# A change to a kernel

A Trainium2 kernel in Tile. Each change is traced through the code before it is run; then its result is given, and at the end why.

## The inputs

From the reference program:

~~~python
D_MODEL = 2048
BATCH = 1
SEQ = 256
DEPTH = 2
N_A_LAYERS = DEPTH // 2
N_B_LAYERS = DEPTH - N_A_LAYERS
RMS_EPS = 1e-6
ROPE_BASE = 10000.0
RET_HEADS = 8
RET_QK_DIM = D_MODEL // RET_HEADS
RET_V_DIM = 2 * D_MODEL // RET_HEADS
RET_CHUNK = 128
MLA_HEADS = D_MODEL // 128
MLA_NOPE_DIM = 128
MLA_ROPE_DIM = 64
MLA_V_DIM = 128
MLA_KV_RANK = 512
MLA_Q_RANK = 3 * MLA_KV_RANK
ATTN_BLOCK = 128
D_FF = 4 * D_MODEL
kernel_name = "yoco_retention_mla_hybrid"
_drawn_inputs = setup_inputs
def setup_inputs(seed: int = 0) -> dict:
    key = jax.random.key(seed)
    ks = jax.random.split(key, 24)
    f32 = jnp.float32
    out_gain = (2.0 * DEPTH) ** -0.5
    def w(k, shape, fan_in, gain=1.0):
        return jax.random.normal(k, shape, f32) * (gain * fan_in ** -0.5)
    def g(k, shape):
        return 1.0 + 0.02 * jax.random.normal(k, shape, f32)
    nA, nB = N_A_LAYERS, N_B_LAYERS
    ret_in_width = 2 * RET_HEADS * RET_QK_DIM + 2 * RET_HEADS * RET_V_DIM
    x = jax.random.normal(ks[0], (BATCH, SEQ, D_MODEL), f32)
    offset = jax.random.randint(ks[1], (BATCH, 1), 0, 1024, dtype=jnp.int32)
    positions = offset + jnp.arange(SEQ, dtype=jnp.int32)[None, :]
    return {
        "x": x,
        "positions": positions,
        "norm_mix": g(ks[2], (DEPTH, D_MODEL)),
        "norm_mlp": g(ks[3], (DEPTH, D_MODEL)),
        "ret_w_in": w(ks[4], (nA, D_MODEL, ret_in_width), D_MODEL),
        "ret_w_out": w(ks[5], (nA, RET_HEADS * RET_V_DIM, D_MODEL), RET_HEADS * RET_V_DIM, out_gain),
        "kv_norm_in": g(ks[6], (D_MODEL,)),
        "mla_w_kv_down": w(ks[7], (D_MODEL, MLA_KV_RANK + MLA_ROPE_DIM), D_MODEL),
        "mla_kv_norm": g(ks[8], (MLA_KV_RANK,)),
        "mla_w_kv_up": w(ks[9], (MLA_KV_RANK, MLA_HEADS * (MLA_NOPE_DIM + MLA_V_DIM)), MLA_KV_RANK),
        "mla_k_nope_norm": g(ks[10], (MLA_NOPE_DIM,)),
        "mla_k_pe_norm": g(ks[11], (MLA_ROPE_DIM,)),
        "mla_w_dq": w(ks[12], (nB, D_MODEL, MLA_Q_RANK), D_MODEL),
        "mla_q_norm": g(ks[13], (nB, MLA_Q_RANK)),
        "mla_w_uq": w(ks[14], (nB, MLA_Q_RANK, MLA_HEADS * (MLA_NOPE_DIM + MLA_ROPE_DIM)), MLA_Q_RANK),
        "mla_q_nope_norm": g(ks[15], (nB, MLA_NOPE_DIM)),
        "mla_q_pe_norm": g(ks[16], (nB, MLA_ROPE_DIM)),
        "mla_w_o": w(ks[17], (nB, MLA_HEADS * MLA_V_DIM, D_MODEL), MLA_HEADS * MLA_V_DIM, out_gain),
        "mlp_w1": w(ks[18], (DEPTH, D_MODEL, D_FF), D_MODEL),
        "mlp_w2": w(ks[19], (DEPTH, D_FF, D_MODEL), D_FF, out_gain),
    }
def setup_inputs(seed=0):
    import zlib
    import numpy as np
    out = dict(_drawn_inputs(seed))
    spreads = {}
    factors = {'norm_mix': 4.4,
     'norm_mlp': 3.551,
     'kv_norm_in': 8.0,
     'mla_kv_norm': 8.0,
     'mla_k_nope_norm': 8.0,
     'mla_k_pe_norm': 8.0,
     'mla_q_norm': 8.0,
     'mla_q_nope_norm': 8.0,
     'mla_q_pe_norm': 8.0}
    for name, (base, spread) in spreads.items():
        noise = np.random.default_rng([zlib.crc32(name.encode()), seed]).standard_normal(out[name].shape)
        drawn = base * np.exp(spread * noise) if base else spread * noise
        out[name] = jnp.asarray(drawn.astype(out[name].dtype))
    for name, factor in factors.items():
        out[name] = (out[name] * factor).astype(out[name].dtype)
    return out
~~~

## The kernel

This version passes the check below. Parts that the changes do not touch are left out, as marked.

~~~python
import itertools
import math
from contextlib import ExitStack
import numpy as np
import concourse.bass as bass
import concourse.tile as tile
from concourse import mybir
from concourse._compat import with_exitstack
F32 = mybir.dt.float32
F32R = mybir.dt.float32r
BF16 = mybir.dt.bfloat16
I32 = mybir.dt.int32
AF = mybir.ActivationFunctionType
ALU = mybir.AluOpType
AX = mybir.AxisListType
PSUM = bass.MemoryType.PSUM
P = 128
NT = 2
class Pairs:
    def __init__(self, tiles, sums, kinds):
        self.tiles, self.sums, self.kinds = tiles, sums, kinds
    def __len__(self):
        n = 0
        while n < len(self.tiles) and (n not in self.kinds or self.sums[n] is not None):
            n += 1
        return n
    def __getitem__(self, i):
        return self.tiles[i], self.sums[i]
S = NT * P
D = 2048
KD = D // P
NB = 4
EPS = 1e-6
RH, RDK, RDV = 8, 256, 512
NOPE, ROPE, MV, KVR, QR = 128, 64, 128, 512, 1536
KV_NBS, Q_NB = (320, 256), 384
GROUPS = (4, 4, 4, 4)
THREE, FOUR, HEAD = (3, 5, 7), (1, 3, 5, 7), (2, 4, 6, 7)
PI = math.pi
G_MIX0, G_MLP0, G_KV, G_MIX1, G_MLP1 = 0, 16, 32, 48, 64
G_CKV, G_CQ, G_KN, G_QN, G_ALL = 80, 84, 96, 97, 98
C_INVR, C_INVM, C_MASK, C_ID, C_ALL = 0, 128, 160, 544, 672
MAGIC = 1.5 * 2.0**23
MAGIC_HI = 1.5 * 2.0**35
def _pi_parts():
    two_pi = 2 * PI
    c1 = round(two_pi * 2**9) / 2**9
    c2 = round((two_pi - c1) * 2**23) / 2**23
    return c1, c2, two_pi - c1 - c2
@with_exitstack
def yoco(ctx: ExitStack, tc: tile.TileContext, a):
    nc = tc.nc
    pool = ctx.enter_context(tc.tile_pool(name="sb", bufs=1))
    psum = ctx.enter_context(tc.tile_pool(name="ps", bufs=1, space=PSUM))
    def f2k(shape, name, dtype=F32):
        return pool.tile([P, *shape], dtype, tag="f2k", bufs=14, name=name)
    def small(w, name):
        return pool.tile([P, w], F32, tag="small", bufs=36, name=name)
    def shaped(t, shape):
        v = t[:, : math.prod(shape)]
        return v.rearrange("p (a b) -> p a b", a=shape[0]) if len(shape) == 2 else v
    def bank(tag, shape, name):
        t = psum.tile([P, 512], F32, tag=tag, bufs=4 if tag == "acc" else 2, name=name)
        return shaped(t, shape)
    def two_banks(name):
        return psum.tile([P, 2, 512], F32, tag="at", bufs=1, name=name)
    def act_tile(name, dtype=F32R):
        return pool.tile([P, 2, 2, S], dtype, tag="act", bufs=24, name=name)
    queue = []
    clock, count = [0], itertools.count()
    def later(n, fn):
        queue.append((clock[0] + n, next(count), fn))
    def run_first():
        i = min(range(len(queue)), key=lambda i: queue[i][:2])
        due, _, fn = queue.pop(i)
        fn()
    def tick():
        clock[0] += 1
        while queue and min(q[0] for q in queue) <= clock[0]:
            run_first()
    def need(items, n):
        while len(items) < n:
            run_first()
    gains = pool.tile([P, G_ALL], F32, name="gains")
    cst = pool.tile([P, C_ALL], F32, name="cst")
    pos_i = pool.tile([P, NT], I32, name="pos_i")
    gpe = pool.tile([P, 2 * ROPE], F32, name="gpe")
# ... lines 88 to 90 left out
    neg_half = pool.tile([P, 16], F32, name="neg_half")
# ... lines 92 to 94 left out
    dram = ctx.enter_context(tc.tile_pool(name="dr", bufs=1, space=bass.MemoryType.DRAM))
    x_home = [[dram.tile([P, 512], F32, name=f"xh_{t}_{b}") for b in range(NB)] for t in range(NT)]
    x = [[None] * NB for t in range(NT)]
    def x_tiles(name):
        def bring(b):
            both = act_tile(f"x_{name}{b}", F32)
            for t in range(NT):
                x[t][b] = both[:, t].rearrange("p i s -> p (i s)")
                nc.gpsimd.dma_start(x[t][b], x_home[t][b])
        for b in range(NB):
            later(2 * b, lambda b=b: bring(b))
    def to_home(c, p):
        for j in range(2):
            for t in range(NT):
                for part in c[t][j]:
                    nc.gpsimd.dma_start(x_home[t][2 * p + j], part, accum_op=ALU.add)
    def into_x(done, c, p):
        for j in range(2):
            later(2 * j, lambda j=j: done(2 * p + j, [c[t][j] for t in range(NT)]))
    def gain(col):
        return gains[:, col : col + 1]
    def rstd(total, n, w, name):
        m = small(w, f"{name}_m")
        nc.gpsimd.tensor_scalar(m, total, 1.0 / n, EPS, op0=ALU.mult, op1=ALU.add)
        r = small(w, f"{name}_r")
        nc.gpsimd.tensor_tensor(r, m, neg_half[:, :w], op=ALU.pow)
        return r
    def rstds(total, sizes, name):
        w = total.free_size()
        m, r = small(w, f"{name}_m"), small(w, f"{name}_r")
        view = m.rearrange("p (t i h) -> p t i h", t=NT, i=len(sizes))
        for i, n in enumerate(sizes):
            nc.vector.tensor_scalar(view[:, :, i], total[:, :, i], 1.0 / n, EPS, op0=ALU.mult, op1=ALU.add)
        nc.gpsimd.tensor_tensor(r, m, neg_half[:, :w], op=ALU.pow)
        return r.rearrange("p (t i h) -> p t i h", t=NT, i=len(sizes))
    def square_sum(src, acc, name):
        junk = pool.tile([P, 512], BF16, tag="junk", bufs=1, name=f"{name}_sq")
        nc.scalar.activation(junk[:, : src.free_size()], src, AF.Square, accum_out=acc)
    def split(h, l, src, scale=None):
        if scale is None:
            nc.scalar.copy(h, src)
            nc.vector.tensor_tensor(l, src, h.bitcast(F32), op=ALU.subtract)
        else:
            nc.scalar.activation(h, src, AF.Copy, scale=scale)
            nc.vector.scalar_tensor_tensor(
                l, src, scale, h.bitcast(F32), op0=ALU.mult, op1=ALU.subtract
            )
    def split_act(v, src, scales=(None, None)):
        if scales == (None, None):
            split(v[:, :, 0], v[:, :, 1], src)
        else:
            for j in range(2):
                split(v[:, j, 0], v[:, j, 1], src[:, j], scales[j])
    def transposed(srcs, name):
        tp = bank("tp", [2, S], name)
        for j in range(2):
            for t in range(NT):
                nc.tensor.transpose(tp[:, j, t * P : (t + 1) * P], srcs(t, j), ident)
        return tp
    def stream(w, chunk, cols, name, use, done=None, before=None):
        raw = pool.tile([P, 2048], F32, tag="raw", bufs=4, name=f"{name}_raw")
# ... lines 156 to 158 left out
        for half in range(2):
            wh = pool.tile([P, 1024], F32R, tag="wh", bufs=5, name=f"{name}_wh{half}")
            wl = pool.tile([P, 1024], F32R, tag="wl", bufs=5, name=f"{name}_wl{half}")
# ... lines 162 to 177 left out
        tick()
    def piece(w, chunk, acc, act, g, nk, nb, name, before=None, done=None):
        if before is None:
            need(act, 2 * g + 2)
        def use(half, wh, wl):
            for j in range(2):
                k = g * 4 + half * 2 + j
                rh, rl = (v[:, j * nb : (j + 1) * nb] for v in (wh, wl))
                for t in range(NT):
                    ah, al = (act[k // 2][:, j, i, t * P : (t + 1) * P] for i in range(2))
                    nc.tensor.matmul(acc[t], ah, rh, start=k == 0, stop=False)
                    nc.tensor.matmul(acc[t], ah, rl, start=False, stop=False)
                    nc.tensor.matmul(acc[t], al, rh, start=False, stop=k == nk - 1)
        stream(
            w, chunk, 4 * nb, f"{name}{g}", use, done and (lambda: done(acc)),
            before and (lambda half: before(2 * g + half)),
        )
    def gemm_t(w, chunk0, act, nk, name, done):
        acc = accs(512, name)
        n = nk // 8
# ... lines 198 to 205 left out
                        def low():
                            nc.tensor.matmul(acc[f][:, 0:S], wl[:, cols], a[:, 0], start=False, stop=False)
# ... lines 208 to 215 left out
    def quad(w, chunk, x, mm, name):
        raw = pool.tile([P, 2048], F32, tag="raw", bufs=4, name=f"{name}_raw")
        nc.sync.dma_start(raw, w[chunk])
        v, more = x
        def a(t, k):
            return [v[:, k, i, t * P : (t + 1) * P] for i in range(2)]
        def s(n):
            return [more[:, n // 2, i, n % 2 * P : (n % 2 + 1) * P] for i in range(2)]
        b = raw.rearrange("p (i n) -> p i n", i=4)
        def parts(src, part):
            n = src.free_size() // 512
            wh, wl = (
                pool.tile([P, 2, 512], F32R, tag=f"w{i}", bufs=5, name=f"{name}_w{i}{part}")[:, :n] for i in "hl"
            )
            split(wh, wl, src)
            return [[i[:, j] for i in (wh, wl)] for j in range(n)]
# ... lines 232 to 257 left out
        mm("c21", a(1, 1), u4)
    def gemm_pair(w, chunk0, act, kinds, name, done):
        made = {}
        total, count = {}, {}
        for seven in kinds:
            for key in ("c11", "c12", "c21"):
                total[key] = total.get(key, 0) + (1 if seven else 2)
            for key in ("p1", "p5", "p6", "p7") if seven else ("c22", "c22"):
                total[key] = total.get(key, 0) + 1
        def get(key):
            if key not in made:
                if key in ("p6", "p7"):
                    both = two_banks(f"{name}_p67")
                    made["p6"], made["p7"] = both[:, 0], both[:, 1]
                else:
                    made[key] = bank("tp" if key[0] == "p" else "acc", [512], f"{name}_{key}")
            return made[key]
        def mm(key, lhs, rhs):
            dst, n = get(key), count.get(key, 0)
            count[key] = n + 1
            (ah, al), (bh, bl) = lhs, rhs
            nc.tensor.matmul(dst, ah, bh, start=n == 0, stop=False)
            nc.tensor.matmul(dst, ah, bl, start=False, stop=False)
            nc.tensor.matmul(dst, al, bh, start=False, stop=n == total[key] - 1)
        for i in range(len(kinds)):
            need(act, i + 1)
            v, more = act[i]
            quad(w, chunk0 + i, (v, more if kinds[i] else None), mm, f"{name}{i}")
            if i == len(kinds) - 1:
                queue.append((clock[0] + 1, -1, lambda: pair_out(made, name, done)))
            tick()
    def pair_out(c, name, done):
        o = {}
        for key in ("c22", "c12", "c11", "c21", "p1", "p5"):
            o[key] = f2k([512], f"{name}_{key}")
            nc.scalar.copy(o[key], c[key])
        v, u = (f2k([512], f"{name}_{i}") for i in "vu")
        nc.vector.tensor_tensor(v, c["p6"], o["p1"], op=ALU.add)
        nc.vector.tensor_tensor(u, c["p7"], v, op=ALU.add)
        def rest():
            nc.vector.tensor_tensor(v, o["p5"], v, op=ALU.subtract)
            nc.vector.tensor_tensor(o["p5"], o["p5"], u, op=ALU.subtract)
            done([[(o["c11"], o["p1"]), (o["c12"], v)], [(o["c21"], u), (o["c22"], o["p5"])]])
        later(1, rest)
    def summed(c):
        for row in c:
            for block in row:
                nc.vector.tensor_tensor(block[0], block[0], block[1], op=ALU.add)
        return [[block[0] for block in row] for row in c]
    def with_sums(blocks, name):
        blocks = blocks.rearrange("p j (t n) -> p (j t) n", t=NT)
        sums = f2k([4, P], f"{name}_sum")
        nc.vector.tensor_tensor(sums[:, 0:2], blocks[:, 0:2], blocks[:, 1:4:2], op=ALU.subtract)
        nc.vector.tensor_tensor(sums[:, 2], sums[:, 1], blocks[:, 0], op=ALU.subtract)
        nc.vector.tensor_tensor(sums[:, 3], blocks[:, 2], sums[:, 2], op=ALU.add)
        more = act_tile(f"{name}_more")
        split_act(more, sums.rearrange("p (j t) n -> p j (t n)", j=2))
        return more
    def accs(nb, name):
        return [bank("acc", [nb], f"{name}_acc{t}") for t in range(NT)]
    def gemm(w, chunk0, act, nk, nb, name, done, before=None):
        acc = accs(nb, name)
        n = nk // 4
        for g in range(n - 1):
            piece(w, chunk0 + g, acc, act, g, nk, nb, name, before)
        last_piece(w, chunk0, acc, act, nk, nb, name, done, before)
    def last_piece(w, chunk0, acc, act, nk, nb, name, done, before=None):
        g = nk // 4 - 1
        piece(w, chunk0 + g, acc, act, g, nk, nb, name, before, done)
    def gemm_blocks(w, chunk_of, act, nk, name, done):
        n = nk // 4
        first = [accs(512, f"{name}{b}") for b in range(2)]
        for b in range(2):
            for g in range(n - 1):
                piece(w, chunk_of(b) + g, first[b], act, g, nk, 512, f"{name}{b}")
        for b in range(2):
            last_piece(w, chunk_of(b), first[b], act, nk, 512, f"{name}{b}", lambda acc, b=b: done(b, acc))
        for b in range(2, NB):
            gemm(w, chunk_of(b), act, nk, 512, f"{name}{b}", lambda acc, b=b: done(b, acc))
    def x_block_t(blocks, b, g0s, outs, name, sums):
        for k2 in range(2):
            tp = transposed(
                lambda t, j: blocks[t][:, (2 * k2 + j) * P : (2 * k2 + j + 1) * P], f"{name}_tp{b}{k2}"
            )
            for g0, out in zip(g0s, outs):
                scales = [gain(g0 + b * 4 + k2 * 2 + j) for j in range(2)]
                v = act_tile(f"{name}{g0}_{b}{k2}")
                if not sums:
                    split_act(v, tp, scales)
                    out.append(v)
                elif 2 * b + k2 in FOUR:
                    u = f2k([2, S], f"{name}u_{b}{k2}")
                    for j in range(2):
                        nc.scalar.activation(u[:, j], tp[:, j], AF.Copy, scale=scales[j])
                    split_act(v, u)
                    out.append((v, with_sums(u, f"{name}{b}{k2}")))
                else:
                    split_act(v, tp, scales)
                    out.append((v, None))
    def x_rstd(ss, name):
        r = []
        for t in range(NT):
            tot = small(1, f"{name}_tot{t}")
            nc.vector.reduce_sum(tot, ss[t], axis=AX.X)
            r.append(rstd(tot, D, 1, f"{name}{t}"))
        return r
    def add_to_x(acc, b, ss, name):
        for t in range(NT):
            for part in acc[t] if isinstance(acc[t], tuple) else (acc[t],):
                nc.vector.tensor_tensor(x[t][b], part, x[t][b], op=ALU.add)
            if ss is not None:
                square_sum(x[t][b], ss[t][:, b : b + 1], f"{name}_{t}{b}")
    def into_next(ss, g0s, outs, r, name, sums=False):
        def done(b, acc):
            add_to_x(acc, b, ss, name)
            blocks = [x[t][b] for t in range(NT)]
            for t in range(NT):
                nc.gpsimd.dma_start(x_home[t][b], blocks[t])
            later(1, lambda: x_block_t(blocks, b, g0s, outs, name, sums))
            if b == NB - 1:
                r.extend(x_rstd(ss, name))
        return done
    c1, c2, c3 = _pi_parts()
    pos_f = pool.tile([P, NT], F32, name="pos_f")
    def sincos(inv, w, name, pos_f=pos_f):
        n = NT * w
        def f2k(shape, name):
            return shaped(act_tile(name, F32).rearrange("p j i s -> p (j i s)"), shape)
# ... lines 386 to 390 left out
        for i in range(2):
            nc.gpsimd.tensor_scalar(k[:, i], flat, 1 / (2 * PI), 0.25 * i, op0=ALU.mult, op1=ALU.add)
        nc.gpsimd.tensor_scalar(k, k, MAGIC, -MAGIC, op0=ALU.add, op1=ALU.add)
        kh = f2k([2, n], f"{name}_kh")
        nc.gpsimd.tensor_scalar(kh, k, MAGIC_HI, -MAGIC_HI, op0=ALU.add, op1=ALU.add)
        kl = f2k([2, n], f"{name}_kl")
        nc.gpsimd.tensor_tensor(kl, k, kh, op=ALU.subtract)
        r = f2k([2, n], f"{name}_rr")
        both = flat.unsqueeze(1).to_broadcast([P, 2, n])
        part = f2k([2, n], f"{name}_part")
        def less(dst, src, kk, c):
            nc.gpsimd.tensor_scalar(part, kk, c, None, op0=ALU.mult)
            nc.gpsimd.tensor_tensor(dst, src, part, op=ALU.subtract)
        less(r, both, kh, c1)
        for kk, c in ((kl, c1), (kh, c2), (kl, c2), (k, c3)):
            less(r, r, kk, c)
        nc.gpsimd.tensor_scalar(r[:, 1], r[:, 1], PI / 2, None, op0=ALU.add)
        nc.gpsimd.tensor_scalar(k, r, 1 / (2 * PI), MAGIC, op0=ALU.mult, op1=ALU.add)
        nc.gpsimd.tensor_scalar(k, k, -MAGIC, None, op0=ALU.add)
        for c in (c1, c2 + c3):
            less(r, r, k, c)
        lim = 3.1415925
        nc.gpsimd.tensor_scalar(r, r, lim, -lim, op0=ALU.min, op1=ALU.max)
        def finish(zero):
            sc = f2k([2, n], f"{name}_sc")
            nc.scalar.activation(sc, r, AF.Sin, bias=zero)
            return sc.rearrange("p i (t w) -> p i t w", t=NT)
        return finish
    scale = (NOPE + ROPE) ** -0.5
    rope_tab = pool.tile([P, 2, S], F32, name="rope_tab")
    pe_tabs = [[pool.tile([P, 2, ROPE], F32, name=f"petab{t}{i}") for i in range(2)] for t in range(NT)]
    gqn = pool.tile([P, 1], F32, name="gqn")
# ... lines 423 to 437 left out
    def ret_tables():
        nc.vector.tensor_copy(pos_f, pos_i)
        ret_sc.append(sincos(cst[:, C_INVR : C_INVR + 128], 128, "tr"))
    def scale_tables():
        r0.extend(x_rstd(ss0, "n0"))
        zero = small(1, "no_turn")
        nc.gpsimd.tensor_scalar(zero, r0[1], 0.0, None, op0=ALU.mult)
        no_turn.append(zero)
        sc = ret_sc[0](zero)
        scaled = f2k([2, NT, P], "tr_scaled")
        for t in range(NT):
            nc.vector.tensor_scalar(scaled[:, :, t], sc[:, :, t], r0[t], None, op0=ALU.mult)
        def turn():
            nc.scalar.copy(rope_tab, transposed(lambda t, j: scaled[:, j, t], "tr_tp"))
        later(2, turn)
    act0, sums0, r0, ret_sc, mla_sc, no_turn = [], [], [], [], [], []
    def first_inputs(c):
# ... lines 455 to 460 left out
        if c in HEAD:
            def again():
                t = f2k([2, S], f"x0s_{c}")
                nc.sync.dma_start(t, a["xt"][:, 2 * c : 2 * c + 2, :])
                def sum_up():
                    for j in range(2):
                        nc.scalar.activation(t[:, j], t[:, j], AF.Copy, scale=gain(G_MIX0 + 2 * c + j))
                    sums0[c] = with_sums(t, f"a0s_{c}")
                later(2, sum_up)
            later({2: 21, 4: 15, 6: 17, 7: 19}[c], again)
    ss0 = [small(NB, f"ss0_{t}") for t in range(NT)]
    def x_in(t, b):
        return a["x"][t * P : (t + 1) * P, b * 512 : (b + 1) * 512]
    def load_x(b):
        for t in range(NT):
            x0 = f2k([512], f"x0_{t}{b}")
            nc.sync.dma_start(x0, x_in(t, b))
            square_sum(x0, ss0[t][:, b : b + 1], f"n0_{t}{b}")
            nc.gpsimd.dma_start(x_home[t][b], x0)
    def start(half):
        first_inputs(half)
        if half == 3:
            nc.sync.dma_start(pos_i, a["pos"])
            nc.sync.dma_start(cst, a["cst"])
            nc.sync.dma_start(gpe, a["gpe"])
        if half == 5:
            ret_tables()
        if half == 7:
            for b in range(NB):
                later(2 + b, lambda b=b: load_x(b))
            later(6, scale_tables)
    def ret_rope(acc, out, name, wait):
        u = f2k([2, S], f"{name}_u")
        for i in range(2):
            nc.scalar.copy(u[:, i], acc[i][:, S:])
            nc.vector.tensor_tensor(u[:, i], acc[i][:, 0:S], u[:, i], op=ALU.add)
        def rotate():
            q = f2k([2, S], f"{name}_q")
            v = f2k([2, S], f"{name}_v")
            cos = rope_tab[:, 1].unsqueeze(1).to_broadcast([P, 2, S])
            nc.vector.tensor_tensor(q, u, cos, op=ALU.mult)
            for i in range(2):
                nc.vector.tensor_tensor(v[:, i], u[:, 1 - i], rope_tab[:, 0], op=ALU.mult)
            nc.vector.tensor_tensor(q[:, 0], q[:, 0], v[:, 0], op=ALU.subtract)
            nc.vector.tensor_tensor(q[:, 1], q[:, 1], v[:, 1], op=ALU.add)
            out.append(q)
        later(wait, rotate)
    def ret_scores(h, qk, out):
        dec = f2k([S], f"dec{h}")
# ... lines 510 to 525 left out
    def ret_out(h, s, v, gate, y_act):
        o = two_banks(f"o{h}")
        ys = []
        for t in range(NT):
            for m in range(t + 1):
                lo = m * S + (t - m) * P
                sh, sl = (i[:, lo : lo + P] for i in s)
                vh, vl = v[m]
                nc.tensor.matmul(o[:, t], sh, vh, start=m == 0, stop=False)
                nc.tensor.matmul(o[:, t], sh, vl, start=False, stop=False)
                nc.tensor.matmul(o[:, t], sl, vh, start=False, stop=m == t)
        for t in range(NT):
            so = small(1, f"so{h}{t}")
# ... lines 539 to 543 left out
        if h == 0:
            no_move, pos = small(1, "no_move"), small(NT, "pos_m")
            nc.gpsimd.tensor_scalar(no_move, ro, 0.0, None, op0=ALU.mult)
            nc.gpsimd.tensor_scalar(pos, pos_f, no_move, None, op0=ALU.add)
            mla_sc.append(sincos(cst[:, C_INVM : C_INVM + 32], 32, "tm", pos))
            later(25, mla_tables)
        def turn():
            for k2 in range(2):
                tp = transposed(lambda t, j: ys[t][:, (2 * k2 + j) * P : (2 * k2 + j + 1) * P], f"ytp{h}{k2}")
                yt = act_tile(f"y{h}{k2}")
                more = None
                if len(y_act) in (HEAD if h < RH // 2 else THREE[1:]):
                    u = f2k([2, S], f"yu{h}{k2}")
                    nc.scalar.copy(u, tp)
                    split_act(yt, u)
                    more = with_sums(u, f"y{h}{k2}")
                else:
                    split_act(yt, tp)
                y_act.append((yt, more))
        later(2, turn)
    ss = [small(NB, f"ss1_{t}") for t in range(NT)]
    act, r = [], []
    into_n1 = into_next(ss, [G_MLP0], [act], r, "n1", True)
    halves = [[], []]
    def ret_projected(h, qk, gate, v, s):
        wait = 0 if h else 8
        def keyed(acc):
            ret_rope(acc, qk, f"rk{h}", max(wait - 4, 0))
            later(max(wait - 4, 0) + (2 if h else 1), ret_scores(h, qk, s))
        gemm_t(a["ret_w_qk"], h * 2, act0, KD, f"rq{h}", lambda acc: ret_rope(acc, qk, f"rq{h}", max(wait - 2, 0)))
        gemm_t(a["ret_w_qk"], (RH + h) * 2, act0, KD, f"rk{h}", keyed)
    def ret_valued(src, h, s, v, gate):
        for t in range(NT):
            vh = f2k([512], f"vh{h}{t}", F32R)
            vl = f2k([512], f"vl{h}{t}", F32R)
            split(vh, vl, src[t], r0[t])
            v.append((vh, vl))
        later(1, lambda: ret_out(h, s, v, gate, halves[h // 4]))
    def ret_out_half(i):
        w = a["ret_w_out"]
        if i:
            x_tiles("ro")
        for p in range(2):
            kinds = THREE[1:] if i else HEAD
            def done(c, p=p):
                into_x(into_n1, c, p) if i else to_home(c, p)
            gemm_pair(w, p * 16 + 8 * i, halves[i], [k in kinds for k in range(8)], f"ro{i}{p}", done)
    for h in range(RH):
        qk, gate, v, s = [], [], [], []
        if h == 0:
            def gated(acc, gate=gate):
                src = [f2k([512], f"gate_raw{t}") for t in range(NT)]
                for t in range(NT):
                    nc.scalar.copy(src[t], acc[t])
                def silu():
                    for t in range(NT):
                        g = f2k([512], f"gate0{t}")
                        nc.scalar.activation(g, src[t], AF.Silu, scale=r0[t])
                        gate.append(g)
                later(8, silu)
            gemm(a["ret_w_gv0"], 0, act0, KD, 512, "rg0", gated, start)
            ret_projected(h, qk, gate, v, s)
# ... lines 606 to 610 left out
        def paired(c, h=h, gate=gate, v=v, s=s):
            c = summed(c)
            for t in range(NT):
                nc.scalar.activation(c[t][0], c[t][0], AF.Silu, scale=r0[t])
                gate.append(c[t][0])
            ret_valued([c[t][1] for t in range(NT)], h, s, v, gate)
# ... lines 617 to 619 left out
        need(r0, NT)
        kinds = HEAD if h > 1 else HEAD[1:]
        gemm_pair(
            a["ret_w_gv"], (h - 1) * 8, Pairs(act0, sums0, kinds), [k in kinds for k in range(8)], f"rp{h}", paired
        )
    ret_out_half(1)
    def mlp(layer, act, r, done):
        w1, w2 = a[f"mlp_w1_{layer}"], a[f"mlp_w2_{layer}"]
        f0 = 0
        for gi, nf in enumerate(GROUPS):
            hid, blocks = [], []
            last = gi == len(GROUPS) - 1
            def up(c, p, hid=hid, blocks=blocks, last=last):
                need(r, NT)
                c = summed(c)
                for t in range(NT):
                    for i in range(2):
                        nc.scalar.activation(c[t][i], c[t][i], AF.Relu, scale=r[t])
                def turn(i):
                    for q in (2 * i, 2 * i + 1):
                        name = f"hid{layer}_{p}{q}"
                        tp = transposed(
                            lambda t, j: c[t][q // 2][:, (q % 2 * 2 + j) * P : (q % 2 * 2 + j + 1) * P], f"{name}_tp"
                        )
                        u = f2k([2, S], f"{name}_u")
                        nc.scalar.activation(u, tp, AF.Square)
                        v = act_tile(name)
                        split_act(v, u)
                        blocks.append((v, with_sums(u, name) if len(blocks) in (THREE if last else FOUR) else None))
                        hid.append(v)
                later(0, lambda: turn(0))
                later(1, lambda: turn(1))
            for p in range(f0 // 2, (f0 + nf) // 2):
                kinds = THREE[not (p or layer) :] if p % 2 or not p else FOUR
                gemm_pair(
                    w1, p * 8, act, [i in kinds for i in range(8)], f"u{layer}_{p}", lambda c, p=p, up=up: up(c, p)
                )
            if last:
                x_tiles(f"mlp{layer}")
            for p in range(2):
                if last and p and layer:
                    for b in (2, 3):
                        need(hid, 2 * nf)
                        gemm(
                            a["mlp_w2t"], (b - 2) * nf, hid, 4 * nf, 512, f"d{layer}_{gi}{b}",
                            lambda acc, b=b: done(b, acc),
                        )
                    continue
                def add(c, p=p, last=last):
                    into_x(done, c, p) if last else to_home(c, p)
                kinds = [i in (FOUR if p and not last else THREE) for i in range(2 * nf)]
                gemm_pair(w2, p * 32 + 2 * f0, blocks, kinds, f"d{layer}_{gi}{p}", add)
            f0 += nf
    ss = [small(NB, f"ss2_{t}") for t in range(NT)]
    act_kv, act_q, r2 = [], [], []
    mlp(0, act, r, into_next(ss, [G_KV, G_MIX1], [act_kv, act_q], r2, "n2"))
    def pe_rope(dst, u, src, t, i, heads):
        def tab(j, lo, n):
            return pe_tabs[t][i][:, j, lo : lo + n].unsqueeze(1).to_broadcast([P, heads, n])
        nc.vector.tensor_tensor(dst, src, tab(0, 0, 64), op=ALU.mult)
        nc.vector.tensor_tensor(u[:, :, 0:32], src[:, :, 32:64], tab(1, 0, 32), op=ALU.mult)
        nc.vector.tensor_tensor(u[:, :, 32:64], src[:, :, 0:32], tab(1, 32, 32), op=ALU.mult)
        nc.vector.tensor_tensor(dst, dst, u, op=ALU.add)
    down = [[], []]
    sck = [small(2, f"sck{t}") for t in range(NT)]
    rc, ckv = [], []
    kpe_t = pool.tile([P, 2, S], F32R, name="kpe_t")
    def downed(acc, b):
        need(r2, NT)
        for t in range(NT):
            d = f2k([KV_NBS[b]], f"down{t}{b}")
            nc.scalar.activation(d, acc[t], AF.Copy, scale=r2[t])
            down[t].append(d)
            square_sum(d[:, 0:S], sck[t][:, b : b + 1], f"ck{t}{b}")
# ... lines 694 to 696 left out
        for t in range(NT):
# ... lines 698 to 708 left out
            for i in range(2):
                nc.scalar.copy(parts[:, 0, i], kp[:, 0, 0])
            nc.vector.tensor_tensor(parts[:, 1, 0], kp[:, 0, 0], parts[:, 0, 0].bitcast(F32), op=ALU.subtract)
            nc.vector.memset(parts[:, 1, 1].bitcast(F32), 0.0)
            kps.append(parts.bitcast(F32))
        def turn():
            tp = transposed(lambda t, j: kps[t][:, j].rearrange("p h c -> p (h c)"), "kpe_tp")
            nc.scalar.copy(kpe_t, tp)
            for k2 in range(2):
                tp = transposed(lambda t, j: down[t][k2][:, j * P : (j + 1) * P], f"ckvtp{k2}")
                v = act_tile(f"ckv{k2}")
                split_act(v, tp, [gain(G_CKV + 2 * k2 + j) for j in range(2)])
                ckv.append(v)
        later(2, turn)
    first = [accs(n, f"kd{b}") for b, n in enumerate(KV_NBS)]
    for rows in (range(2), range(2, 4)):
        for b, n in enumerate(KV_NBS):
            for g in rows:
                piece(
                    a[f"mla_w_kv_down_{b}"], g, first[b], act_kv, g, KD, n, f"kd{b}",
                    done=(lambda acc, b=b: downed(acc, b)) if g == 3 else None,
                )
    ssq = [small(3, f"ssq{t}") for t in range(NT)]
    cq, rq = [], []
    def queried(acc, b):
        cqb = []
        for t in range(NT):
            c = f2k([512], f"cq{b}{t}")
            nc.scalar.activation(c, acc[t], AF.Copy, scale=r2[t])
            square_sum(c, ssq[t][:, b : b + 1], f"cq{b}{t}")
            cqb.append(c)
            if b == 2:
                tot = small(1, f"cqtot{t}")
                nc.vector.reduce_sum(tot, ssq[t], axis=AX.X)
                rq.append(rstd(tot, QR, 1, f"cq{t}"))
        def turn():
            for k2 in range(2):
                tp = transposed(lambda t, j: cqb[t][:, (2 * k2 + j) * P : (2 * k2 + j + 1) * P], f"cqtp{b}{k2}")
                v = act_tile(f"cq{b}{k2}")
                split_act(v, tp, [gain(G_CQ + b * 4 + 2 * k2 + j) for j in range(2)])
                cq.append(v)
        later(1, turn)
    for b in range(3):
        gemm(a["mla_w_dq"], b * 4, act_q, KD, 512, f"dq{b}", lambda acc, b=b: queried(acc, b))
    k_t, v_s, vs = [], [], []
    def keyed(acc, b):
        if b % 2 == 0:
            vs.append(act_tile(f"v{b}", F32))
        vt = vs[-1][:, b % 2].rearrange("p t (h c) -> p t h c", h=2)
        v_s.append(vt)
        kr = []
        s2 = small(2 * NT, f"skn{b}").rearrange("p (t i h) -> p t i h", t=NT, i=1)
        for t in range(NT):
            src = acc[t].rearrange("p (h c) -> p h c", h=2)
            k = f2k([2, 2, NOPE], f"kn{b}{t}")
            nc.scalar.activation(k[:, 0], src[:, :, 0:NOPE], AF.Copy, scale=rc[t])
            nc.scalar.activation(vt[:, t], src[:, :, NOPE:], AF.Copy, scale=rc[t])
            nc.vector.tensor_tensor(k[:, 1], k[:, 0], k[:, 0], op=ALU.mult)
            nc.vector.reduce_sum(s2[:, t, 0], k[:, 1], axis=AX.X)
            kr.append(k)
        rn = rstds(s2, [NOPE], f"kn{b}")
        for t in range(NT):
            k = kr[t]
            nc.vector.tensor_tensor(
                k[:, 1], k[:, 0], rn[:, t, 0].unsqueeze(2).to_broadcast([P, 2, NOPE]), op=ALU.mult
            )
        def turn():
            tp = transposed(lambda t, j: kr[t][:, 1, j], f"kntp{b}")
            kt = act_tile(f"kt{b}")
            split(kt[:, 0], kt[:, 1], tp, gain(G_KN))
            k_t.append(kt)
        later(2, turn)
    for b in range(8):
        gemm(a["mla_w_kv_up"], b, ckv, 4, 512, f"ku{b}", lambda acc, b=b: keyed(acc, b))
    nc.vector.tensor_scalar(gqn, gain(G_QN), scale, None, op0=ALU.mult)
    o_act = []
    def query(acc, b):
        qr, qu = [], []
        sq = small(4 * NT, f"sq{b}").rearrange("p (t i h) -> p t i h", t=NT, i=2)
        for t in range(NT):
            q = f2k([2, 192], f"qs{b}{t}")
            nc.scalar.activation(q.rearrange("p h c -> p (h c)"), acc[t], AF.Copy, scale=rq[t])
            u = f2k([2, 192], f"qu{b}{t}")
            nc.scalar.activation(u.rearrange("p h c -> p (h c)"), acc[t], AF.Square, scale=rq[t])
            nc.vector.reduce_sum(sq[:, t, 0], u[:, :, 0:NOPE], axis=AX.X)
            nc.vector.reduce_sum(sq[:, t, 1], u[:, :, NOPE:], axis=AX.X)
            qu.append((q, u))
        r = rstds(sq, [NOPE, ROPE], f"qn{b}")
        for t in range(NT):
            q, u = qu[t]
            for i, cols in enumerate((slice(0, NOPE), slice(NOPE, NOPE + ROPE))):
                n = cols.stop - cols.start
                nc.vector.tensor_tensor(
                    q[:, :, cols], q[:, :, cols], r[:, t, i].unsqueeze(2).to_broadcast([P, 2, n]), op=ALU.mult
                )
            flat = u.rearrange("p h c -> p (h c)")
            pe = flat[:, 0 : 2 * ROPE]
            tmp = flat[:, 2 * ROPE : 4 * ROPE].rearrange("p (h c) -> p h c", h=2)
            pe_rope(pe.rearrange("p (h c) -> p h c", h=2), tmp, q[:, :, NOPE:], t, 1, 2)
            parts = f2k([2, 2, ROPE], f"qpp{b}{t}", F32R)
            pe = pe.rearrange("p (h c) -> p h c", h=2)
            nc.vector.tensor_copy(parts[:, :, 0], pe)
            nc.vector.tensor_tensor(parts[:, :, 1], pe, parts[:, :, 0].bitcast(F32), op=ALU.subtract)
            qr.append((q, parts.bitcast(F32)))
        def turn():
            tp = transposed(lambda t, j: qr[t][0][:, j, 0:NOPE], f"qntp{b}")
            raw = f2k([2, S], f"qt{b}")
            nc.scalar.activation(raw, tp, AF.Copy, scale=gqn)
            qt = [f2k([2, S], f"qt{b}{i}", F32R) for i in range(2)]
            split(qt[0], qt[1], raw)
            tp = transposed(lambda t, j: qr[t][1][:, j].rearrange("p i c -> p (i c)"), f"qptp{b}")
            qpe = f2k([2, S], f"qpe{b}", F32R)
            nc.scalar.copy(qpe, tp)
            later(3, lambda: score(b, qt, qpe))
        later(3, turn)
    def score(b, qt, qpe):
        sc = two_banks(f"s{b}")
        for hh in range(2):
            for t in range(NT):
                dst = sc[:, hh, t * P : t * P + (t + 1) * P]
                qs = slice(t * P, (t + 1) * P)
                n = (t + 1) * P
                qh, ql = (i[:, hh, qs] for i in qt)
                kh, kl = (k_t[b][:, i, hh, :n] for i in range(2))
                nc.tensor.matmul(dst, qh, kh, start=True, stop=False)
                nc.tensor.matmul(dst, qh, kl, start=False, stop=False)
                nc.tensor.matmul(dst, ql, kh, start=False, stop=False)
                for i in range(2):
                    nc.tensor.matmul(dst, qpe[:, hh, qs], kpe_t[:, i, :n], start=False, stop=i == 1)
        p = [f2k([2, (t + 1) * P], f"p{b}{t}") for t in range(NT)]
        for t in range(NT):
            cols = slice(t * P, t * P + (t + 1) * P)
            cut = mask[:, cols].unsqueeze(1).to_broadcast([P, 2, (t + 1) * P])
            nc.vector.tensor_tensor(p[t], sc[:, :, cols], cut, op=ALU.add)
        neg = small(4, f"mx{b}")
        den = small(4, f"den{b}")
        inv = small(4, f"inv{b}")
        for t in range(NT):
            nc.vector.tensor_reduce(neg[:, 2 * t : 2 * t + 2], p[t], axis=AX.X, op=ALU.max, negate=True)
        for t in range(NT):
            for hh in range(2):
                i = 2 * t + hh
                view = p[t][:, hh]
                nc.scalar.activation(view, view, AF.Exp, bias=neg[:, i : i + 1], accum_out=den[:, i : i + 1])
        nc.vector.reciprocal(inv, den)
        for t in range(NT):
            for hh in range(2):
                i = 2 * t + hh
                view = p[t][:, hh]
                nc.scalar.activation(view, view, AF.Copy, scale=inv[:, i : i + 1])
        def turn():
            pt = []
            for hh in range(2):
                tp = bank("tp", [3 * P], f"ptp{b}{hh}")
                for i, src in enumerate((p[0][:, hh], p[1][:, hh, 0:P], p[1][:, hh, P:])):
                    nc.tensor.transpose(tp[:, i * P : (i + 1) * P], src, ident)
                o = f2k([3 * P], f"pt{b}{hh}")
                nc.scalar.copy(o, tp)
                pt.append(o)
            later(2, lambda: values(b, pt))
        later(3, turn)
    def values(b, pt):
        o = bank("tp", [2, S], f"ao{b}")
        for hh in range(2):
            nc.tensor.matmul(o[:, hh], v_s[b][:, 0, hh], pt[hh][:, 0:S], start=True, stop=False)
            nc.tensor.matmul(o[:, hh, P:S], v_s[b][:, 1, hh], pt[hh][:, S:], start=False, stop=True)
        v = act_tile(f"ot{b}")
        split_act(v, o)
        o_act.append(v)
    for b in range(8):
        gemm(a["mla_w_uq"], b * 3, cq, 12, Q_NB, f"uq{b}", lambda acc, b=b: query(acc, b))
    ss = [small(NB, f"ss3_{t}") for t in range(NT)]
    act, r = [], []
    x_tiles("wo")
    gemm_blocks(a["mla_w_o"], lambda b: b * 4, o_act, KD, "wo", into_next(ss, [G_MLP1], [act], r, "n3", True))
    def finish(b, acc):
        add_to_x(acc, b, None, "")
        for t in range(NT):
            nc.sync.dma_start(a["out"][t * P : (t + 1) * P, b * 512 : (b + 1) * 512], x[t][b])
    mlp(1, act, r, finish)
    while queue:
        run_first()
def _chunks(w, nb, kb=4):
    k, n = w.shape
    w = w.reshape(k // (kb * P), kb, P, n // nb, nb).transpose(3, 0, 2, 1, 4)
    return np.ascontiguousarray(w).reshape(-1, P, kb * nb)
def _quads(w):
    k, n = w.shape
    w = w.reshape(k // 256, 2, P, n // 1024, 2, 512).transpose(3, 0, 2, 1, 4, 5)
    w = np.stack([w[:, :, :, 0, 0], w[:, :, :, 0, 1], w[:, :, :, 1, 1], w[:, :, :, 1, 0]], axis=3)
    return np.ascontiguousarray(w).reshape(-1, P, 2048)
# ... lines 900 to 916 left out
def kernel(**inputs):
# ... lines 918 to 921 left out
    def cols(v):
        return v.reshape(-1, P).T
    mix, mlp = g["norm_mix"], g["norm_mlp"]
    gains = np.concatenate(
        [cols(v) for v in (
            mix[0], mlp[0], g["kv_norm_in"], mix[1], mlp[1], g["mla_kv_norm"], g["mla_q_norm"][0],
            g["mla_k_nope_norm"], g["mla_q_nope_norm"][0],
        )], axis=1)
# ... lines 930 to 935 left out
    arrays = {
        "x": x,
        "xt": x.T.reshape(KD, P, S).transpose(1, 0, 2),
        "pos": g["positions"].reshape(NT, P).T,
        "gains": gains,
        "gpe": np.broadcast_to(gpe, (P, 2 * ROPE)),
        "cst": cst,
        "decay": dec,
        "ret_w_qk": _chunks(w_in[:, : 2 * RH * RDK], RDK, 8),
        "ret_w_gv0": _chunks(gv[:, 0].reshape(D, 2 * RDV), RDV),
        "ret_w_gv": _quads(gv[:, 1:].reshape(D, (RH - 1) * 2 * RDV)),
        "ret_w_out": _quads(g["ret_w_out"][0]),
        "mla_w_kv_up": _chunks(g["mla_w_kv_up"], 512),
        "mla_w_dq": _chunks(g["mla_w_dq"][0], 512),
        "mla_w_uq": _chunks(g["mla_w_uq"][0], Q_NB),
        "mla_w_o": _chunks(g["mla_w_o"][0], 512),
    }
    down = g["mla_w_kv_down"]
    arrays["mla_w_kv_down_0"] = _chunks(np.concatenate([down[:, :256], down[:, 512:]], axis=1), KV_NBS[0])
    arrays["mla_w_kv_down_1"] = _chunks(down[:, 256:512], KV_NBS[1])
    for i in range(2):
        arrays[f"mlp_w1_{i}"] = _quads(g["mlp_w1"][i])
        arrays[f"mlp_w2_{i}"] = _quads(g["mlp_w2"][i])
    arrays["mlp_w2t"] = _chunks(g["mlp_w2"][1][-512 * GROUPS[-1] :, 1024:], 512)
    arrays = {n: np.ascontiguousarray(v) for n, v in arrays.items()}
    nc = bacc.Bacc("TRN2", target_bir_lowering=False, num_devices=1)
    aps = {
        n: nc.dram_tensor(f"in_{n}", v.shape, mybir.dt.from_np(v.dtype), kind="ExternalInput").ap()
        for n, v in arrays.items()
    }
    aps["out"] = nc.dram_tensor("out_0", (S, D), F32, kind="ExternalOutput").ap()
# ... lines 967 to 971 left out
~~~

## The check

Each version is built for the chip and then run in the instruction-level simulator with its race detector on. The run must end, and the outputs must be finite and agree with the reference within bounds. A version can fail by a data race, a semaphore race, a deadlock, NaN or inf, wrong values, a read of memory that it has not written, or a refusal by the build. The simulator fills memory that was never written with NaN and refuses most reads of bytes that still belong to an earlier tile. Tile gives a tile its slot at its first write; tiles of one tag take their slots in the order in which the code first writes them, while other ready work may be reordered; a deadlock over slots is found when the kernel is built.

## Change 1, to the kernel above

~~~diff
--- before.py
+++ after.py
@@ -35,7 +35,7 @@
 NOPE, ROPE, MV, KVR, QR = 128, 64, 128, 512, 1536
 KV_NBS, Q_NB = (320, 256), 384
 GROUPS = (4, 4, 4, 4)
-THREE, FOUR, HEAD = (3, 5, 7), (1, 3, 5, 7), (2, 4, 6, 7)
+THREE, FOUR, HEAD, QUERY = (3, 5, 7), (1, 3, 5, 7), (2, 4, 6, 7), (4, 5, 6, 7)
 PI = math.pi
 G_MIX0, G_MLP0, G_KV, G_MIX1, G_MLP1 = 0, 16, 32, 48, 64
 G_CKV, G_CQ, G_KN, G_QN, G_ALL = 80, 84, 96, 97, 98
@@ -327,30 +327,36 @@
     def gemm_blocks(w, chunk_of, act, nk, name, done):
         n = nk // 4
         first = [accs(512, f"{name}{b}") for b in range(2)]
-        for b in range(2):
-            for g in range(n - 1):
+        for g in range(n - 1):
+            for b in range(2):
                 piece(w, chunk_of(b) + g, first[b], act, g, nk, 512, f"{name}{b}")
         for b in range(2):
             last_piece(w, chunk_of(b), first[b], act, nk, 512, f"{name}{b}", lambda acc, b=b: done(b, acc))
         for b in range(2, NB):
             gemm(w, chunk_of(b), act, nk, 512, f"{name}{b}", lambda acc, b=b: done(b, acc))
-    def x_block_t(blocks, b, g0s, outs, name, sums):
+    def x_block_t(blocks, b, g0s, outs, name, kinds, wait):
         for k2 in range(2):
             tp = transposed(
                 lambda t, j: blocks[t][:, (2 * k2 + j) * P : (2 * k2 + j + 1) * P], f"{name}_tp{b}{k2}"
             )
-            for g0, out in zip(g0s, outs):
+            for g0, out, sums in zip(g0s, outs, kinds):
                 scales = [gain(g0 + b * 4 + k2 * 2 + j) for j in range(2)]
                 v = act_tile(f"{name}{g0}_{b}{k2}")
                 if not sums:
                     split_act(v, tp, scales)
                     out.append(v)
-                elif 2 * b + k2 in FOUR:
+                elif 2 * b + k2 in sums:
                     u = f2k([2, S], f"{name}u_{b}{k2}")
                     for j in range(2):
                         nc.scalar.activation(u[:, j], tp[:, j], AF.Copy, scale=scales[j])
                     split_act(v, u)
-                    out.append((v, with_sums(u, f"{name}{b}{k2}")))
+                    if wait is None:
+                        out.append((v, with_sums(u, f"{name}{g0}_{b}{k2}")))
+                        continue
+                    out.append([v, None])
+                    def sum_up(u=u, pair=out[-1], name=f"{name}{g0}_{b}{k2}"):
+                        pair[1] = with_sums(u, name)
+                    later(wait + k2, sum_up)
                 else:
                     split_act(v, tp, scales)
                     out.append((v, None))
@@ -367,13 +373,13 @@
                 nc.vector.tensor_tensor(x[t][b], part, x[t][b], op=ALU.add)
             if ss is not None:
                 square_sum(x[t][b], ss[t][:, b : b + 1], f"{name}_{t}{b}")
-    def into_next(ss, g0s, outs, r, name, sums=False):
+    def into_next(ss, g0s, outs, r, name, kinds, wait=None):
         def done(b, acc):
             add_to_x(acc, b, ss, name)
             blocks = [x[t][b] for t in range(NT)]
             for t in range(NT):
                 nc.gpsimd.dma_start(x_home[t][b], blocks[t])
-            later(1, lambda: x_block_t(blocks, b, g0s, outs, name, sums))
+            later(1, lambda: x_block_t(blocks, b, g0s, outs, name, kinds, wait))
             if b == NB - 1:
                 r.extend(x_rstd(ss, name))
         return done
@@ -563,7 +569,7 @@
         later(2, turn)
     ss = [small(NB, f"ss1_{t}") for t in range(NT)]
     act, r = [], []
-    into_n1 = into_next(ss, [G_MLP0], [act], r, "n1", True)
+    into_n1 = into_next(ss, [G_MLP0], [act], r, "n1", [FOUR])
     halves = [[], []]
     def ret_projected(h, qk, gate, v, s):
         wait = 0 if h else 8
@@ -645,7 +651,7 @@
                         nc.scalar.activation(u, tp, AF.Square)
                         v = act_tile(name)
                         split_act(v, u)
-                        blocks.append((v, with_sums(u, name) if len(blocks) in (THREE if last else FOUR) else None))
+                        blocks.append((v, with_sums(u, name) if len(blocks) in ((HEAD if layer else THREE) if last else FOUR) else None))
                         hid.append(v)
                 later(0, lambda: turn(0))
                 later(1, lambda: turn(1))
@@ -667,12 +673,12 @@
                     continue
                 def add(c, p=p, last=last):
                     into_x(done, c, p) if last else to_home(c, p)
-                kinds = [i in (FOUR if p and not last else THREE) for i in range(2 * nf)]
+                kinds = [i in ((HEAD if layer else THREE) if last else FOUR if p else THREE) for i in range(2 * nf)]
                 gemm_pair(w2, p * 32 + 2 * f0, blocks, kinds, f"d{layer}_{gi}{p}", add)
             f0 += nf
     ss = [small(NB, f"ss2_{t}") for t in range(NT)]
     act_kv, act_q, r2 = [], [], []
-    mlp(0, act, r, into_next(ss, [G_KV, G_MIX1], [act_kv, act_q], r2, "n2"))
+    mlp(0, act, r, into_next(ss, [G_KV, G_MIX1], [act_kv, act_q], r2, "n2", [(), QUERY], 8))
     def pe_rope(dst, u, src, t, i, heads):
         def tab(j, lo, n):
             return pe_tabs[t][i][:, j, lo : lo + n].unsqueeze(1).to_broadcast([P, heads, n])
@@ -719,7 +725,7 @@
                 v = act_tile(f"ckv{k2}")
                 split_act(v, tp, [gain(G_CKV + 2 * k2 + j) for j in range(2)])
                 ckv.append(v)
-        later(2, turn)
+        later(3, turn)
     first = [accs(n, f"kd{b}") for b, n in enumerate(KV_NBS)]
     for rows in (range(2), range(2, 4)):
         for b, n in enumerate(KV_NBS):
@@ -730,11 +736,11 @@
                 )
     ssq = [small(3, f"ssq{t}") for t in range(NT)]
     cq, rq = [], []
-    def queried(acc, b):
+    def queried(src, b, wait, dst=None):
         cqb = []
         for t in range(NT):
-            c = f2k([512], f"cq{b}{t}")
-            nc.scalar.activation(c, acc[t], AF.Copy, scale=r2[t])
+            c = dst[t] if dst else f2k([512], f"cq{b}{t}")
+            nc.scalar.activation(c, src[t], AF.Copy, scale=r2[t])
             square_sum(c, ssq[t][:, b : b + 1], f"cq{b}{t}")
             cqb.append(c)
             if b == 2:
@@ -747,9 +753,14 @@
                 v = act_tile(f"cq{b}{k2}")
                 split_act(v, tp, [gain(G_CQ + b * 4 + 2 * k2 + j) for j in range(2)])
                 cq.append(v)
-        later(1, turn)
-    for b in range(3):
-        gemm(a["mla_w_dq"], b * 4, act_q, KD, 512, f"dq{b}", lambda acc, b=b: queried(acc, b))
+        later(wait, turn)
+    def queried_pair(c):
+        c = summed(c)
+        for j in range(2):
+            block = [c[t][j] for t in range(NT)]
+            queried(block, j, 1 + j, block)
+    gemm_pair(a["mla_w_dq"], 0, act_q, [k in QUERY for k in range(8)], "dq0", queried_pair)
+    gemm(a["mla_w_dq2"], 0, [v for v, _ in act_q], KD, 512, "dq2", lambda acc: queried(acc, 2, 1))
     k_t, v_s, vs = [], [], []
     def keyed(acc, b):
         if b % 2 == 0:
@@ -819,8 +830,8 @@
             tp = transposed(lambda t, j: qr[t][1][:, j].rearrange("p i c -> p (i c)"), f"qptp{b}")
             qpe = f2k([2, S], f"qpe{b}", F32R)
             nc.scalar.copy(qpe, tp)
-            later(3, lambda: score(b, qt, qpe))
-        later(3, turn)
+            later((3, 2, 1)[max(b - 5, 0)], lambda: score(b, qt, qpe))
+        later(3 if b < 7 else 2, turn)
     def score(b, qt, qpe):
         sc = two_banks(f"s{b}")
         for hh in range(2):
@@ -865,26 +876,33 @@
                 o = f2k([3 * P], f"pt{b}{hh}")
                 nc.scalar.copy(o, tp)
                 pt.append(o)
-            later(2, lambda: values(b, pt))
-        later(3, turn)
+            later(2 if b < 6 else 1, lambda: values(b, pt))
+        later(3 if b < 5 else 2, turn)
     def values(b, pt):
         o = bank("tp", [2, S], f"ao{b}")
         for hh in range(2):
             nc.tensor.matmul(o[:, hh], v_s[b][:, 0, hh], pt[hh][:, 0:S], start=True, stop=False)
             nc.tensor.matmul(o[:, hh, P:S], v_s[b][:, 1, hh], pt[hh][:, S:], start=False, stop=True)
+        u = f2k([2, S], f"ou{b}")
+        nc.scalar.copy(u, o)
         v = act_tile(f"ot{b}")
-        split_act(v, o)
+        split_act(v, u)
         o_act.append(v)
     for b in range(8):
         gemm(a["mla_w_uq"], b * 3, cq, 12, Q_NB, f"uq{b}", lambda acc, b=b: query(acc, b))
     ss = [small(NB, f"ss3_{t}") for t in range(NT)]
     act, r = [], []
     x_tiles("wo")
-    gemm_blocks(a["mla_w_o"], lambda b: b * 4, o_act, KD, "wo", into_next(ss, [G_MLP1], [act], r, "n3", True))
+    gemm_blocks(a["mla_w_o"], lambda b: b * 4, o_act, KD, "wo", into_next(ss, [G_MLP1], [act], r, "n3", [FOUR]))
     def finish(b, acc):
-        add_to_x(acc, b, None, "")
-        for t in range(NT):
-            nc.sync.dma_start(a["out"][t * P : (t + 1) * P, b * 512 : (b + 1) * 512], x[t][b])
+        for t in range(NT):
+            cuts = 2 if b == NB - 1 and t == NT - 1 else 1
+            n = 512 // cuts
+            for i in range(cuts):
+                for part in acc[t] if isinstance(acc[t], tuple) else (acc[t],):
+                    y = x[t][b][:, i * n : (i + 1) * n]
+                    nc.vector.tensor_tensor(y, part[:, i * n : (i + 1) * n], y, op=ALU.add)
+                nc.sync.dma_start(a["out"][t * P : (t + 1) * P, b * 512 + i * n : b * 512 + (i + 1) * n], y)
     mlp(1, act, r, finish)
     while queue:
         run_first()
@@ -946,7 +964,8 @@
         "ret_w_gv": _quads(gv[:, 1:].reshape(D, (RH - 1) * 2 * RDV)),
         "ret_w_out": _quads(g["ret_w_out"][0]),
         "mla_w_kv_up": _chunks(g["mla_w_kv_up"], 512),
-        "mla_w_dq": _chunks(g["mla_w_dq"][0], 512),
+        "mla_w_dq": _quads(g["mla_w_dq"][0][:, :1024]),
+        "mla_w_dq2": _chunks(g["mla_w_dq"][0][:, 1024:], 512),
         "mla_w_uq": _chunks(g["mla_w_uq"][0], Q_NB),
         "mla_w_o": _chunks(g["mla_w_o"][0], 512),
     }
~~~

### Trace

1. The diff, in order.
   - The constant `QUERY` is added.
   - `gemm_blocks` interleaves `b` inside `g` (four `acc` banks).
   - `x_block_t` takes `kinds` and `wait`. It may append a list `[v, None]` that `sum_up` fills later (`f2k` `u`, `act` `more`).
   - `into_next` forwards both, at three call sites.
   - `mlp` uses `HEAD` for the last group of layer 1.
   - The `downed` turn moves from 2 to 3 ticks.
   - `queried` takes `src`, `wait`, `dst`. `dq` becomes one `gemm_pair` plus one `gemm` on `mla_w_dq2`.
   - Attention delays shrink for late `b`.
   - `values` gains an `f2k` tile `ou`.
   - `finish` adds and stores directly, halving its last block.
   - The host arrays are split.

2. Weights. `_quads` of a 2048 x 1024 slice gives 2048/256 = 8 chunks of [P, 2048]. `gemm_pair(..., 0, act_q, ...)` reads chunks 0 to 7. `_chunks` of 2048 x 512 gives 4 chunks, and `gemm` with `nk` 16 reads 0 to 3. `aps` is built from `arrays.items()`, so both names exist. Block j of the pair is columns 512j, and `dq2` is columns 1024 on, which matches `G_CQ + b * 4`.

3. Is `more` still `None` when `quad` uses it? Let T be the clock at the last `d` quad of layer 0, before its tick.
   - `pair_out` runs at T+1 and `rest` at T+2. `into_x` runs `done(2)` at T+2 and `done(3)` at T+4.
   - `x_block_t` therefore runs at T+3 and T+5. `later(wait + k2, sum_up)` with 8 puts the sums of blocks 4 to 7 at T+11, T+12, T+13, T+14.
   - The eight kv pieces each tick. The first runs at clock T+1 and the last tick gives T+9.
   - Quads 0 to 3 raise it to T+13, so quad 4 runs at T+13 and quad 7 at T+16.
   - Each sum precedes its quad by two ticks. `need` only runs entries sooner. `v, more = act[i]` unpacks the list after it has been filled.

4. Do closures bind correctly? `u=u, pair=out[-1], name=...` are defaults, so each `sum_up` keeps its own. For `G_KV`, `()` is falsy and plain tiles are appended, which `piece` indexes directly. For `G_MIX1`, blocks 0 to 3 are tuples and 4 to 7 lists, and `[v for v, _ in act_q]` runs after `need(act, 8)`. The shapes hold.

5. Slots while `u` waits. Four `u` tiles hold `f2k` slots from T+3 or T+5 until T+11 to T+14. The eight `pair_out` tiles are half freed by `done(2)` and wholly by `done(3)`, so the printed live count is 6 at T+3 and 4 after T+5. `downed` adds four `down` tiles and two `parts`, then `with_sums` one: 11 of 14. Its temporaries are partly left out (694 to 708) and cannot be counted. The printed count leaves three slots free.

6. `act` slots. During the last `d` pair: 8 hid, 3 sums, 4 x, 4 `act_kv`, 4 `act_q` = 23 of 24, as in the earlier code. The new four `more` tiles come at T+11 or later, after the hid and x tiles have their last readers. `act_q` 8, `more` 4, `ckv` 2, and `cq` 6 sum to 20. There is room.

7. PSUM `tp` (two banks). `p1` and `p5` are first written at the first seven-product quad, index 4 of `dq0`, at clock T+13, and held until `pair_out` at T+17. Does a transpose fall inside? The `downed` turn takes three `tp` banks. If `downed(1)` runs on the tick to T+9, as the pair's completion does, the turn is at T+12. The exact tick sits in the left-out part of `stream`. One tick later gives T+13, still ahead of quad 4 in code. The `queried` turns come after `pair_out` has copied `p1` and `p5`.

8. `acc` (four banks). `dq0` writes c11, c12, c21, and c22, and the kv accumulators hold the same four. Their release needs only the ScalarE copies in `downed`, which depend on `r2` and on matmuls already issued, not on `dq0`. `dq2` writes its two banks after `pair_out` is in the code. No cycle forms.

9. `queried_pair`. `summed` returns `c[t][j]`, row t, column block j, as `up` uses it. The activation scales in place by `r2[t]` and then squares. `r2` was filled by `done(3)`, and `need(r2, NT)` in `downed` guards it. The turns come one and two ticks after `rest`, which itself runs after `dq2` piece 0. The `dq2` completion is after piece 3. Hence `cq` grows in order 0, 1, 2, and `ssq` columns 0 and 1 are written before `reduce_sum`.

10. Could attention heads overtake, since `o_act.append` fixes the order? With query at 3b:
    - `score`: b=5 at 21, b=6 at 18+3+2 = 23, b=7 at 21+2+1 = 24.
    - The probability turns: 23, 25, 26 for b=5, 6, 7.
    - `values`: b=4 at 23, b=5 at 25, b=6 at 26, b=7 at 27.
    The order is strict. The interleaved `gemm_blocks` needs 4 at clock 23, 6 at 25, and 8 at 27, and all are met.

11. `f2k` in attention. At query(7), the live tiles are q and parts of 6 (4), qt and qpe of 5 (3), and p of 4 (2), which is 9. The four q and u tiles make 13 and the first `parts` 14. The first u is then free, so the second `parts` fits. This equals the steady state of earlier b. At 23 the entry count is 11, and turn(7) rises to 12. `ou` is written after the value matmuls have released both `pt` tiles. Fourteen are never exceeded.

12. `gemm_blocks`. `first[0]` and `first[1]` are separate banks, each with `start=k == 0` at its own g=0, so interleaving cannot clear another group's bits. The Trainium skill's PSUM page makes the `first_mm` clear cover only the output's own bank.

13. `mlp` sums. Last group of layer 1: `blocks` and `kinds` both use `HEAD` for p=0, while p=1 uses `hid`. Layer 0 uses `THREE` on both. Other groups build `FOUR`, which covers `THREE`. With the first seven-product quad now at 2, do the transposes clear `tp`? turn(0) runs on the tick after quad 0 and turn(1) on the tick after quad 1, both ahead of quad 2's `p1`.

14. `finish`. `acc[t]` is a tuple from the pair or a PSUM slice from `gemm`, and both accept column slices. VectorE has one PSUM input. The halves write columns 1536 to 1791 and 1792 to 2047, and every other block is whole. The first store and second add touch disjoint bytes of a tracked tile.

15. `values`: ScalarE copies the bank to SBUF, then `split_act(v, u)` takes shape [P, 2, S], as in other callers. All operands are legal.

16. Weighing. No fault followed from the printed lines. The riskiest new access is `more` of blocks 4 to 7 in `quad`, closed by `later(wait + k2, sum_up)` landing two ticks early. Next come the `f2k` slots during `downed`, where the temporaries are unseen. The forecast is that the version passes.

Verdict before the run: it passes the check (chance of passing: 85 in 100).

### Result

The version passed the check. It also gave the right result on a Trainium2 chip.

## Why change 1 passed

A near version deadlocked:

~~~text
DeadlockException: Deadlock detected!
Tile hid1_72_tp_21587 (needed by I-21588, InstMatmult from kernel.py::152) is waiting for a slot of tag 'tp' of pool 'ps' (bufs=2); all of that tag's slots are held by d1_30_p1_21545, d1_30_p5_21566.
Tile d1_323_raw_21982 (needed by I-21983, InstDMACopy from kernel.py::157) is waiting for a slot of tag 'raw' of pool 'sb' (bufs=4); all of that tag's slots are held by d1_307_raw_21806, d1_320_raw_21866, d1_321_raw_21908, d1_322_raw_21942.
[cut]
~~~

From that version to this one (the hunks that bear on the fault; 6 others are left out):

~~~diff
--- before.py
+++ after.py
@@ -646,5 +652,5 @@
                         v = act_tile(name)
                         split_act(v, u)
-                        blocks.append((v, with_sums(u, name) if len(blocks) in (THREE if last and not layer else FOUR) else None))
+                        blocks.append((v, with_sums(u, name) if len(blocks) in ((HEAD if layer else THREE) if last else FOUR) else None))
                         hid.append(v)
                 later(0, lambda: turn(0))
@@ -668,10 +674,10 @@
                 def add(c, p=p, last=last):
                     into_x(done, c, p) if last else to_home(c, p)
-                kinds = [i in (FOUR if (layer if last else p) else THREE) for i in range(2 * nf)]
+                kinds = [i in ((HEAD if layer else THREE) if last else FOUR if p else THREE) for i in range(2 * nf)]
                 gemm_pair(w2, p * 32 + 2 * f0, blocks, kinds, f"d{layer}_{gi}{p}", add)
             f0 += nf
     ss = [small(NB, f"ss2_{t}") for t in range(NT)]
     act_kv, act_q, r2 = [], [], []
-    mlp(0, act, r, into_next(ss, [G_KV, G_MIX1], [act_kv, act_q], r2, "n2", [(), QUERY]))
+    mlp(0, act, r, into_next(ss, [G_KV, G_MIX1], [act_kv, act_q], r2, "n2", [(), QUERY], 8))
     def pe_rope(dst, u, src, t, i, heads):
         def tab(j, lo, n):
~~~

The place that the message names is the last group of layer 1, where the down pair starts while its last hidden blocks are still to be made. Let T be the clock at the last quad of the up pair. `pair_out` runs at T+1. Quad 0 of `d1_30` is written at T+1, and its tick to T+2 runs `rest`, `up` and `turn(0)`. Quad 1 is written at T+2, and its tick to T+3 runs `turn(1)`.

In this version the kinds are `HEAD if layer`, that is (2, 4, 6, 7). So `p1` and `p5` are first written in quad 2, after the transposes of `turn(1)`.

The near version had `FOUR if (layer if last else p) else THREE`, so quad 1 was already a seven-product quad. Its `p1` and `p5` took both `tp` banks, and `pair_out` frees them only after quad 7. The transposes of `turn(1)` came next in code, yet quads 6 and 7 need the blocks that they make. The message names this cycle: `hid1_72_tp_21587` waits while `d1_30_p1_21545` and `d1_30_p5_21566` hold `tp`. The `raw` wait is likely a consequence.

The deciding rule is printed: `bank` gives `tp` two slots, and the check states that tiles of one tag are first written in code order. The kernel before the change was safe through `THREE`, first index 3.

The trace in hindsight. The forecast was right. Step 13 decided it: it asked whether the transposes clear `tp` and placed `turn(0)` and `turn(1)` ahead of quad 2's `p1`, which the recount and the near version's message confirm. Step 16 ranked the late `more` as riskiest instead; the count for it in step 3 (sums at T+11 to T+14, quads at T+13 to T+16) holds.

Steps 5, 7 and 10 rested partly on left-out lines: the temporaries of `downed`, and the tick on which `stream` runs `done`. The pass settles those doubts for the build and the simulator, and the right result on the chip agrees.

To carry over. When a change moves the first use of banks held across a whole accumulation pair to an earlier iteration, check that every deferred transpose which shares the tag and feeds that pair comes before it in code order.
